# A change to a kernel

A Trainium2 kernel in Tile for eight cores. Each change is traced through the code before it is run; then its result is given, and at the end why.

## The inputs

From the reference program:

~~~python
D_MODEL = 1024
BATCH = 1
SEQ = 1024
DEPTH = 1
GRID_W = 64
CTX_LEN = 256
CHUNK = 64
EPS = 1e-6
NEG_BIG = -1e30
ML_HEADS = 4
ML_QK = D_MODEL // 8
ML_V = D_MODEL // 4
GLA_HEADS = 4
GLA_QK = D_MODEL // 8
GLA_V = D_MODEL // 4
GLA_RANK = 16
GLA_TAU = 16.0
CONV_K = 3
N_GROUPS = 4
EXPERTS_PER_GROUP = 4
N_EXPERTS = N_GROUPS * EXPERTS_PER_GROUP
TOP_K = 2
D_EXPERT = D_MODEL // 2
MOE_BLOCK = 128
ML_QK_W = ML_HEADS * ML_QK
ML_V_W = ML_HEADS * ML_V
GLA_QK_W = GLA_HEADS * GLA_QK
GLA_V_W = GLA_HEADS * GLA_V
IN_SIZES = (ML_QK_W, ML_QK_W, ML_V_W, ML_V_W, 4 * ML_HEADS,
            GLA_QK_W, GLA_QK_W, GLA_V_W, GLA_V_W, 2 * GLA_RANK,
            D_MODEL, D_MODEL)
IN_WIDTH = sum(IN_SIZES)
kernel_name = 'hybrid_mlstm_gla_hmoe_dit'
_drawn_inputs = setup_float32
def setup_float32(seed: int = 0) -> dict:
    key = jax.random.key(0)
    ks = jax.random.split(key, 26)
    def nrm(k, shape, scale):
        return jax.random.normal(k, shape, jnp.float32) * scale
    L = DEPTH
    d = D_MODEL
    inv = d ** -0.5
    gate_offset = jnp.array([0.0, 3.0], jnp.float32)[None, None, :, None]
    return {
        'x': nrm(ks[0], (BATCH, SEQ, d), 1.0),
        'c': nrm(ks[1], (BATCH, d), 1.0),
        'ctx': nrm(ks[2], (BATCH, CTX_LEN, d), 1.0),
        'c_ctx': nrm(ks[3], (d,), 1.0),
        'w_mod': nrm(ks[4], (L, d, 6 * d), 0.5 * inv),
        'b_mod': nrm(ks[5], (L, 6 * d), 0.01),
        'g_norm1': 1.0 + nrm(ks[6], (L, d), 0.1),
        'w_in': nrm(ks[7], (L, d, IN_WIDTH), inv),
        'ml_conv': nrm(ks[8], (L, CONV_K, CONV_K, 2 * ML_QK_W), 1.0 / CONV_K),
        'ml_conv_b': nrm(ks[9], (L, 2 * ML_QK_W), 0.01),
        'b_mgate': (nrm(ks[10], (L, 2, 2, ML_HEADS), 0.1) + gate_offset).reshape(L, 4 * ML_HEADS),
        'ml_norm': 1.0 + nrm(ks[11], (L, ML_V_W), 0.1),
        'gla_w2': nrm(ks[12], (L, 2, GLA_RANK, GLA_QK_W), GLA_RANK ** -0.5),
        'gla_b2': nrm(ks[13], (L, 2, GLA_QK_W), 0.01),
        'gla_norm': 1.0 + nrm(ks[14], (L, GLA_V_W), 0.1),
        'w_proj_m': nrm(ks[15], (L, ML_V_W, d), ML_V_W ** -0.5),
        'w_proj_g': nrm(ks[16], (L, GLA_V_W, d), GLA_V_W ** -0.5),
        'w_out': nrm(ks[17], (L, d, d), inv),
        'g_norm2': 1.0 + nrm(ks[18], (L, d), 0.1),
        'w_grp': nrm(ks[19], (L, d, N_GROUPS), inv),
        'b_grp': nrm(ks[20], (L, N_GROUPS), 0.01),
        'w_rexp': nrm(ks[21], (L, d, N_EXPERTS), inv),
        'b_rexp': nrm(ks[22], (L, N_EXPERTS), 0.01),
        'w_up': nrm(ks[23], (L, N_EXPERTS, d, 2 * D_EXPERT), inv),
        'w_down': nrm(ks[24], (L, N_EXPERTS, D_EXPERT, d), D_EXPERT ** -0.5),
        'g_final': 1.0 + nrm(ks[25], (d,), 0.1),
    }
def setup_float32(seed=0):
    import zlib
    import numpy as np
    out = dict(_drawn_inputs(seed))
    spreads = {}
    factors = {'ctx': 4.483,
     'c_ctx': 6.714,
     'b_mod': 4.567,
     'ml_conv_b': 23.532,
     'ml_norm': 4.913,
     'gla_w2': 2.827,
     'gla_b2': 27.295,
     'gla_norm': 4.153,
     'b_grp': 36.402,
     'b_rexp': 33.886}
    for name, (base, spread) in spreads.items():
        noise = np.random.default_rng([zlib.crc32(name.encode()), seed]).standard_normal(out[name].shape)
        drawn = base * np.exp(spread * noise) if base else spread * noise
        out[name] = __import__('jax').numpy.asarray(drawn.astype(out[name].dtype))
    for name, factor in factors.items():
        out[name] = (out[name] * factor).astype(out[name].dtype)
    return out
def setup_inputs():
    return {k: jnp.asarray(v).astype(jnp.bfloat16) for k, v in setup_float32(0).items()}
~~~

## The kernel

This version passes the check below. Parts that the changes do not touch are left out, as marked.

~~~python
import math
import concourse.bass as bass
from concourse import mybir
from concourse.kernels.custom_comms.mesh import tile_mesh_allgather_device, tile_mesh_alltoall_device, tile_mesh_reducescatter_device
F32 = mybir.dt.float32
BF = mybir.dt.bfloat16
ACT = mybir.ActivationFunctionType
ALU = mybir.AluOpType
AX = mybir.AxisListType
ds = bass.ds
GROUPS = [list(range(8))]
EPS = 1e-6
QSCALE = 128.0 ** -0.5
# ... lines 14 to 16 left out
def kernel(tc, ins, outs):
    nc = tc.nc
    V, S, G, T, Y = nc.vector, nc.scalar, nc.gpsimd, nc.tensor, nc.sync
# ... lines 20 to 28 left out
    def bc(ap, n):
        return ap.unsqueeze(ap.ndim if hasattr(ap, "ndim") else len(ap.shape)).to_broadcast(list(ap.shape) + [n])
    from contextlib import ExitStack
    with ExitStack() as es:
        cst = es.enter_context(tc.sbuf_pool(name="cst", bufs=1))
        big = es.enter_context(tc.sbuf_pool(name="big", bufs=1))
        es1 = ExitStack()
        hw = es.enter_context(tc.sbuf_pool(name="hw", bufs=1))
        psA = es.enter_context(tc.psum_pool(name="psA", bufs=4))
        psB = es.enter_context(tc.psum_pool(name="psB", bufs=2))
        psC = es.enter_context(tc.psum_pool(name="psC", bufs=2))
        def pa(shape, dt=F32):
            return psA.tile(shape, dt, name="pa")
        def pb(shape, dt=F32):
            return psB.tile(shape, dt, name="pb")
        def pc(shape, dt=F32):
            return psC.tile(shape, dt, name="pc")
        early = es1.enter_context(tc.sbuf_pool(name="early", bufs=1))
# ... lines 47 to 55 left out
        S.dma_start(out=xc[:], in_=ins["ctx"][0][ds(pid * 32, 32), :])
# ... lines 57 to 59 left out
        S.dma_start(out=rows[16:24, :], in_=ins["g_norm1"][0, :].rearrange("(k p) -> k p", p=128))
        cb = ins["ml_conv_b"][0, :].rearrange("(j n) -> j n", j=2)
        cw = ins["ml_conv"][0].rearrange("a b n -> (a b) n")
        G.dma_start(out=rows[30:32, :], in_=cb[:, ds(hd * 128, 128)])
        G.dma_start(out=rows[32:41, :], in_=cw[:, ds(hd * 128, 128)])
        G.dma_start(out=rows[41:50, :], in_=cw[:, ds(hd * 128 + 512, 128)])
        G.dma_start(out=rows[50:52, :], in_=ins["gla_b2"][0][:, ds(hd * 128, 128)])
# ... lines 67 to 96 left out
        def late_loads():
            S.copy(out=wout[0:1, 0, 0:1], in_=vsb[0:1, 4, 0:1])
            Y.dma_start(out=wout[:], in_=ins["w_out"][0].rearrange("(k p) n -> p k n", p=128))
            Y.dma_start(out=wr[:, :, 0:4], in_=ins["w_grp"][0].rearrange("(k p) n -> p k n", p=128))
            Y.dma_start(out=wr[:, :, 4:20], in_=ins["w_rexp"][0].rearrange("(k p) n -> p k n", p=128))
            Y.dma_start(out=br[:, 0:4], in_=ins["b_grp"][0:1, :].to_broadcast([128, 4]))
            Y.dma_start(out=br[:, 4:20], in_=ins["b_rexp"][0:1, :].to_broadcast([128, 16]))
            Y.dma_start(out=g2b[:], in_=ins["g_norm2"][0:1, :].to_broadcast([128, 1024]))
            Y.dma_start(out=gfb[:], in_=ins["g_final"][:].unsqueeze(0).to_broadcast([128, 1024]))
            Y.dma_start(out=ydram[:, :].rearrange("(p c) (a d) -> p (c a) d", p=128, d=256), in_=zrow[:].unsqueeze(1).to_broadcast([128, 32, 256]))
            for g_ in range(4):
                Y.dma_start(out=wdn[:, g_, :, :], in_=dn_src[g_, ds(jx, 1), ds(hf, 1), :, :, :].squeeze(1).squeeze(0))
# ... lines 109 to 111 left out
        G.affine_select(out=idf[:], in_=onesf[:], pattern=[[1, 128]], compare_op=ALU.is_equal, fill=0.0, base=0, channel_multiplier=-1)
        idb = cst.tile([128, 128], BF, name="idb")
        V.tensor_copy(out=idb[:], in_=idf[:])
# ... lines 115 to 119 left out
        G.affine_select(out=utri[:], in_=oneb[:], pattern=[[1, 128]], compare_op=ALU.is_gt, fill=0.0, base=0, channel_multiplier=-1)
# ... lines 121 to 132 left out
        pcols = pb([128, 64], BF)
        T.transpose(pcols[:, 0:52], rows[:, :], idb[0:52, 0:52])
        cols = cst.tile([128, 64], F32, name="cols")
        V.tensor_copy(out=cols[:, 0:52], in_=pcols[:, 0:52])
        cth = cst.tile([128, 16], F32, name="cth")
        S.activation(out=cth[:], in_=cols[:, 0:16], func=ACT.Tanh, scale=0.5)
        V.scalar_tensor_tensor(out=cth[:], in0=cth[:], scalar=1.0, in1=cols[:, 0:16], op0=ALU.add, op1=ALU.mult)
        cs = cst.tile([128, 2, 8], BF, name="cs")
        V.tensor_scalar(out=cs[:].rearrange("p a b -> p (a b)"), in0=cth[:], scalar1=0.5, scalar2=None, op0=ALU.mult)
# ... lines 142 to 146 left out
        V.scalar_tensor_tensor(out=xn[:], in0=xo[:], scalar=1.0, in1=xo[:], op0=ALU.mult, op1=ALU.mult, accum_out=ss[:, 0:1])
        V.scalar_tensor_tensor(out=cn[:], in0=xc[:], scalar=1.0, in1=xc[:], op0=ALU.mult, op1=ALU.mult, accum_out=ss[0:32, 1:2])
# ... lines 149 to 152 left out
        pt = pa([128, 8, 128], BF)
        for k in range(8):
            T.transpose(pt[:, k, :], xn[:, k * 128:(k + 1) * 128], idb[:])
        V.tensor_copy(out=hsend[:, :, 0:128], in_=pt[:])
        pt = pa([128, 8, 32], BF)
        for k in range(8):
            T.transpose(pt[:, k, :], cn[:, k * 128:(k + 1) * 128], idb[0:32, 0:32])
        V.tensor_copy(out=hsend[:, :, 128:160], in_=pt[:])
        hT0 = early.tile([128, 8, 8, 160], BF, name="hT0")
        tile_mesh_allgather_device(tc, hT0[:].rearrange("p r k t -> p r (k t)"), hsend[:].rearrange("p k t -> p (k t)"), "R p f -> S p R f", replica_groups=GROUPS, stream="h")
        def mod_part(wm, nv):
            pm = pb([128, 2, 2])
# ... lines 165 to 171 left out
        V.tensor_tensor(out=mine1[:], in0=pm[:], in1=bc(cols[:, 24:26], 2), op=ALU.add)
# ... lines 173 to 175 left out
        for v in range(2):
            V.tensor_copy(out=sh1[:, v, :].rearrange("p (r b) -> p r b", b=2), in_=ev1[:, 0:4, :].rearrange("p r (b v) -> p r b v", v=2)[:, :, :, v])
            V.scalar_tensor_tensor(out=A1[:, v, :].rearrange("p (r b) -> p r b", b=2), in0=ev1[:, 4:8, :].rearrange("p r (b v) -> p r b v", v=2)[:, :, :, v],
                                   scalar=1.0, in1=cols[:, 16:24].rearrange("p (r b) -> p r b", b=2), op0=ALU.add, op1=ALU.mult)
        hT = hw.tile([128, 8, 1280], BF, name="hT")
        for k in range(8):
            ox, ix = hT[:, k, 256:1280].rearrange("p (r t) -> p r t", t=128), hT0[:, :, k, 0:128]
            oc, ic = hT[:, k, 0:256].rearrange("p (r t) -> p r t", t=32), hT0[:, :, k, 128:160]
            V.tensor_scalar(out=ox, in0=ix, scalar1=A1[:, 0, k:k + 1], scalar2=sh1[:, 0, k:k + 1], op0=ALU.mult, op1=ALU.add)
            S.activation(out=oc, in_=ic, func=ACT.Identity, scale=A1[:, 1, k:k + 1], bias=sh1[:, 1, k:k + 1])
        dbg("hT", hT[:])
        V.tensor_copy(out=W[0:1, 0, 256:257], in_=hT0[0:1, 0, 0, 0:1])
        load_W2()
        mine2 = cst.tile([128, 2, 2], F32, name="mine2")
        ev2 = cst.tile([128, 8, 4], F32, name="ev2")
        SEG = [(0, 256), (256, 512), (768, 512)]
        vsb = big.tile([128, 10, 260], BF, name="vsb")
        G.memset(vsb[:, :, 256:260], 1.0)
        gate = big.tile([128, 8, 256], BF, name="gate")
        pay = big.tile([128, 8, 512], BF, name="pay")
        rcv = big.tile([128, 8, 512], BF, name="rcv")
        hss = cst.tile([128, 2, 8], F32, name="hss")
        wmod2 = pay[:].rearrange("p c n -> p (c n)").rearrange("p (a k n) -> p a k n", a=2, k=8)
        for p in range(2):
            Y.dma_start(out=wmod2[:, p, :, :], in_=wm_src[:, :, ds(pid * 256 + (p + 1) * 2048, 256)])
        def mod2():
            for p in range(2):
                pm = mod_part(wmod2[:, p, :, :], 1)
                V.tensor_tensor(out=mine2[:, p, :], in0=pm[:, :, 0], in1=cols[:, 26 + 2 * p:28 + 2 * p], op=ALU.add)
        es1.close()
        def proj_T(lhs, si):
            s0, sn = SEG[si]
            pt = pa([128, 512])
            for k in range(8):
                l = lhs(k)
                T.matmul(pt[0:l.shape[-1], 0:sn], lhsT=l, rhs=hT[:, k, s0:s0 + sn], start=(k == 0), stop=(k == 7))
            return pt
        def proj_vo(c):
            pt = pa([128, 512])
            n = 256 if c < 2 else 512
            for k in range(8):
                T.matmul(pt[:, 0:n], lhsT=hT[:, k, c * 128:(c + 1) * 128], rhs=W[:, k, 256:256 + n], start=(k == 0), stop=(k == 7))
            S.copy(out=vsb[:, c, 0:256], in_=pt[:, 0:256])
            return pt
        def proj_mg(c):
            pt = pa([128, 512])
            for k in range(8):
                T.matmul(pt[:, 0:256], lhsT=hT[:, k, (c + 2) * 128:(c + 3) * 128], rhs=W[:, k, 800:1056], start=(k == 0), stop=(k == 7))
            S.activation(out=pay[:, c, 256:512], in_=pt[:, 0:256], func=ACT.Tanh, scale=0.5)
        wpm = hT[:].rearrange("p k t -> p (k t)")[:, 0:8192].rearrange("p (k n) -> p k n", n=1024)
        wpg = W[:].rearrange("p k t -> p (k t)")[:, 0:8192].rearrange("p (k n) -> p k n", n=1024)
# ... lines 227 to 235 stand in the diff
            y = aw.tile([128, 256], BF, name="yrow")
            V.scalar_tensor_tensor(out=y[:], in0=h, scalar=hss[:, 1, c:c + 1], in1=gate[:, c, :], op0=ALU.mult, op1=ALU.mult)
            return y
        def fin_send(c, y):
            pt = pb([128, 2, 128], BF)
            for b in range(2):
                T.transpose(pt[:, b, :], y[:, b * 128:(b + 1) * 128], idb[:])
# ... lines 243 to 257 stand in the diff
            with ar as ar, aw as aw:
                nrm = ar.tile([128, 256], BF, name="nrm")
                Y.dma_start(out=nrm[:], in_=ins["ml_norm"][0:1, ds(hd * 256, 256)].to_broadcast([128, 256]))
                for r, off in enumerate([0, 8, 4, 12]):
                    V.tensor_copy(out=wx[:, :, 32 * r:32 * r + 1], in_=W[:, :, ds(hd + 768 + off, 1)])
                nrh = ar.tile([128, 256], BF, name="nrh")
                V.tensor_scalar(out=nrh[:], in0=nrm[:], scalar1=0.5, scalar2=None, op0=ALU.mult)
                qkx = [qkp[:, j, 0:1188].rearrange("p (r c) -> p r c", c=66) for j in range(2)]
                qkc = qkp[:, 1, 1188:1446]
                dgs = ar.tile([128, 18, 128], BF, name="dgs")
                for i in range(18):
                    V.tensor_scalar(out=dgs[:, i, :], in0=idb[:], scalar1=cols[:, 32 + i:33 + i], scalar2=None, op0=ALU.mult)
                gi = ar.tile([33, 1280], F32, name="gi")
                lf = ar.tile([33, 1280], F32, name="lf")
                af = ar.tile([33, 1280], F32, name="af")
                Fc = ar.tile([33, 1280], F32, name="Fc")
                M = ar.tile([33, 1280], F32, name="M")
                R = ar.tile([97, 1280], F32, name="R")
                for t_ in (gi, lf, af, R):
                    G.memset(t_[:], 0.0)
                def scan_pos(s0, sn):
                    return (256 - s0 - sn) if s0 < 256 else (256 + 1280 - s0 - sn)
                def bview(row, s0, sn):
                    p0 = scan_pos(s0, sn)
                    return row[32:33, p0:p0 + sn][:, ::-1]
                for si, (s0, sn) in enumerate(SEG):
                    pt = proj_T(lambda k: wx[:, k, :], si)
                    V.tensor_scalar(out=gi[0:1, s0:s0 + sn], in0=pt[0:1, 0:sn], scalar1=bg[0:1, :], scalar2=None, op0=ALU.add)
                    V.tensor_scalar(out=bview(gi, s0, sn), in0=pt[32:33, 0:sn], scalar1=bg[32:33, :], scalar2=None, op0=ALU.add)
                    S.activation(out=af[0:1, s0:s0 + sn], in_=pt[64:65, 0:sn], func=ACT.Abs, bias=bg[64:65, :])
                    S.activation(out=bview(af, s0, sn), in_=pt[96:97, 0:sn], func=ACT.Abs, bias=bg[96:97, :])
                    V.tensor_scalar(out=lf[0:1, s0:s0 + sn], in0=pt[64:65, 0:sn], scalar1=bg[64:65, :], scalar2=0.0, op0=ALU.add, op1=ALU.min)
                    V.tensor_scalar(out=bview(lf, s0, sn), in0=pt[96:97, 0:sn], scalar1=bg[96:97, :], scalar2=0.0, op0=ALU.add, op1=ALU.min)
                S.activation(out=af[:], in_=af[:], func=ACT.Exp, scale=-1.0)
                S.activation(out=af[:], in_=af[:], func=ACT.Ln, bias=1.0)
                V.tensor_tensor_scan(Fc[:], lf[:], af[:], 0.0, ALU.add, ALU.subtract)
                g = gi
                V.tensor_tensor(out=g[:], in0=gi[:], in1=Fc[:], op=ALU.subtract)
                V.tensor_tensor_scan(M[:], g[:], g[:], NEG, ALU.max, ALU.max)
                wu = lf
                V.tensor_tensor(out=wu[:].rearrange("p (c t) -> p c t", t=128), in0=g[:].rearrange("p (c t) -> p c t", t=128),
                                in1=M[:].rearrange("p (c t) -> p c t", t=128)[:, :, 127:128].to_broadcast([33, 10, 128]), op=ALU.subtract)
                enm = af
                V.tensor_tensor(out=enm[:], in0=Fc[:], in1=M[:], op=ALU.add)
                V.tensor_scalar(out=enm[:], in0=enm[:], scalar1=-88.0, scalar2=None, op0=ALU.max)
                G.tensor_copy(out=R[0:1, :], in_=g[0:1, :])
                for s0, sn in ((0, 256), (256, 1024)):
                    V.tensor_copy(out=R[32:33, s0:s0 + sn], in_=bview(g, s0, sn))
                S.activation(out=R[64:65, :], in_=wu[0:1, :], func=ACT.Exp)
                for s0, sn in ((0, 256), (256, 1024)):
                    S.activation(out=R[96:97, s0:s0 + sn], in_=bview(wu, s0, sn), func=ACT.Exp)
                S.activation(out=Fc[0:1, :], in_=enm[0:1, :], func=ACT.Exp, scale=-1.0)
                for s0, sn in ((0, 256), (256, 1024)):
                    S.activation(out=Fc[32:33, s0:s0 + sn], in_=bview(enm, s0, sn), func=ACT.Exp, scale=-1.0)
# ... lines 312 to 318 left out
                qk = ar.tile([128, 2, 1280], BF, name="qk")
                for j in range(2):
                    for si, (s0, sn) in enumerate(SEG):
                        if si == 0 and j == 0:
                            continue
                        pt = pa([128, 512])
                        if si == 0:
                            for dx in range(3):
                                T.matmul(pt[:, 0:256], lhsT=dgs[:, j * 9 + 3 + dx, :], rhs=qkc[:, dx:dx + 256], start=(dx == 0), stop=(dx == 2))
                        else:
                            r0 = 8 * (si - 1)
                            for dy in range(3):
                                for dx in range(3):
                                    i = dy * 3 + dx
                                    T.matmul(pt[:].rearrange("p (r c) -> p r c", c=64), lhsT=dgs[:, j * 9 + i, :], rhs=qkx[j][:, r0 + dy:r0 + dy + 8, dx:dx + 64], start=(i == 0), stop=(i == 8))
                        S.activation(out=qk[:, j, s0:s0 + sn], in_=pt[:, 0:sn], func=ACT.Silu, bias=cols[:, 30 + j:31 + j])
                colt = {nm: ar.tile([128, 2, 10], F32, name="col" + nm) for nm in ("g", "wu", "enm")}
                for q in range(3):
                    cc_ = range(4 * q, min(4 * q + 4, 10))
                    pt = pa([128, 4, 97])
                    for i, c in enumerate(cc_):
                        T.transpose(pt[:, i, :], R[:, c * 128:(c + 1) * 128], idf[0:97, 0:97])
                    for nm, r0 in (("g", 0), ("wu", 64)):
                        for d in range(2):
                            V.tensor_copy(out=colt[nm][:, d, 4 * q:4 * q + len(cc_)], in_=pt[:, 0:len(cc_), r0 + 32 * d])
                pt = pa([128, 10, 33])
                for c in range(10):
                    T.transpose(pt[:, c, :], Fc[:, c * 128:(c + 1) * 128], idf[0:33, 0:33])
                for d in range(2):
                    V.tensor_copy(out=colt["enm"][:, d, :], in_=pt[:, :, 32 * d])
                lnq = ar.tile([128, 1], F32, name="lnq")
                G.memset(lnq[:], math.log(QSCALE))
                ends = ar.tile([128, 2, 10], F32, name="ends")
                prev = ar.tile([128, 2, 10], F32, name="prev")
                dec = ar.tile([128, 2, 10], F32, name="dec")
                D = ar.tile([128, 2, 8, 128], BF, name="D")
                wq = ar.tile([128, 2, 8, 128], BF, name="wq")
                for d in range(2):
                    r = 32 * d
                    e = 127 if d == 0 else 0
                    pts = []
                    for si, (s0, sn) in enumerate(SEG):
                        pt = pa([128, 512])
                        T.matmul(pt[:, 0:sn], lhsT=onesf[r:r + 1, :], rhs=(M[0:1, s0:s0 + sn] if d == 0 else bview(M, s0, sn)), start=True, stop=True)
                        pts.append(pt)
                        V.tensor_copy(out=ends[:, d, s0 // 128:(s0 + sn) // 128], in_=pt[:, 0:sn].rearrange("p (c t) -> p c t", t=128)[:, :, e])
                    if d == 0:
                        V.tensor_copy(out=prev[:, 0, 1:10], in_=ends[:, 0, 0:9])
                        V.tensor_copy(out=prev[:, 0, 0:1], in_=ends[:, 0, 0:1])
                    else:
                        V.tensor_copy(out=prev[:, 1, 0:9], in_=ends[:, 1, 1:10])
                        V.tensor_copy(out=prev[:, 1, 9:10], in_=ends[:, 1, 0:1])
                        V.tensor_copy(out=prev[:, 1, 1:2], in_=ends[:, 1, 1:2])
                    V.tensor_tensor(out=dec[:, d, :], in0=prev[:, d, :], in1=ends[:, d, :], op=ALU.subtract)
                    for hf in range(2):
                        ps3 = pts[1 + hf][:].rearrange("p (c t) -> p c t", t=128)
                        aD = aw.tile([128, 4, 128], F32, name="aD")
                        V.tensor_tensor(out=aD[:], in0=bc(colt["g"][:, d, 2 + 4 * hf:6 + 4 * hf], 128), in1=ps3, op=ALU.subtract)
                        sg_ = 1 if d == 0 else -1
                        G.affine_select(out=aD[:], in_=aD[:], pattern=[[0, 4], [sg_, 128]], compare_op=ALU.is_ge, fill=NEG, base=0, channel_multiplier=-sg_)
                        S.activation(out=D[:, d, 4 * hf:4 * hf + 4, :], in_=aD[:], func=ACT.Exp)
                        aW = aw.tile([128, 4, 128], F32, name="aW")
                        V.tensor_tensor(out=aW[:], in0=bc(prev[:, d, 2 + 4 * hf:6 + 4 * hf], 128), in1=ps3, op=ALU.subtract)
                        S.activation(out=wq[:, d, 4 * hf:4 * hf + 4, :], in_=aW[:], func=ACT.Exp, bias=lnq[:])
                S.activation(out=dec[:], in_=dec[:], func=ACT.Exp)
                dbg("ml_qk", qk[:])
                kw = ar.tile([128, 2, 10, 128], BF, name="kw")
                for (c0, cn) in ((0, 2), (2, 8)):
                    pt = pb([128, 8, 128], BF)
                    for c in range(cn):
                        T.transpose(pt[:, c, :], qk[:, 1, (c0 + c) * 128:(c0 + c + 1) * 128], idb[:])
                    for d in range(2):
                        V.tensor_tensor(out=kw[:, d, c0:c0 + cn, :], in0=pt[:, 0:cn, :], in1=bc(colt["wu"][:, d, c0:c0 + cn], 128), op=ALU.mult)
# ... lines 392 to 403 stand in the diff
                        V.scalar_tensor_tensor(out=gate[:, c - 2, :], in0=tg[:], scalar=1.0, in1=nrh[:], op0=ALU.add, op1=ALU.mult)
# ... lines 405 to 411 stand in the diff
                        T.matmul(pt[:], lhsT=kw[:, d, j, :], rhs=vsb[:, j, 0:257], start=True, stop=True)
                        if i == 0:
                            V.tensor_copy(out=Cs[:, d, :], in_=pt[:])
                        else:
# ... lines 416 to 450 stand in the diff
            ar = tc.sbuf_pool(name="garm", bufs=1)
            aw = tc.sbuf_pool(name="garmw", bufs=3)
            with ar as ar, aw as aw:
                nrm = ar.tile([128, 256], BF, name="gnrm")
                Y.dma_start(out=nrm[:], in_=ins["gla_norm"][0:1, ds(hd * 256, 256)].to_broadcast([128, 256]))
                w2p = ar.tile([32, 2, 128], BF, name="w2p")
                G.memset(w2p[:], 0.0)
                for d in range(2):
                    Y.dma_start(out=w2p[16 * d:16 * d + 16, d, :], in_=ins["gla_w2"][0, d][:, ds(hd * 128, 128)])
                lrT = ar.tile([32, 1280], BF, name="lrT")
                for si, (s0, sn) in enumerate(SEG):
                    pt = proj_T(lambda k: W[:, k, 768:800], si)
                    S.copy(out=lrT[:, s0:s0 + sn], in_=pt[0:32, 0:sn])
                nrh = ar.tile([128, 256], BF, name="nrh")
                V.tensor_scalar(out=nrh[:], in0=nrm[:], scalar1=0.5, scalar2=None, op0=ALU.mult)
                ob = ar.tile([128, 128], BF, name="ob")
                G.memset(ob[:], 1.0)
                bdm = ar.tile([128, 4, 32], BF, name="bdm")
                G.affine_select(out=bdm[:], in_=ob[:].rearrange("p (a b) -> p a b", b=32), pattern=[[-32, 4], [0, 32]], compare_op=ALU.is_ge, fill=0.0, base=0, channel_multiplier=1)
                G.affine_select(out=bdm[:], in_=bdm[:], pattern=[[32, 4], [0, 32]], compare_op=ALU.is_ge, fill=0.0, base=31, channel_multiplier=-1)
                msk = ar.tile([128, 2, 128], BF, name="msk")
                bflat = bdm[:].rearrange("p a b -> p (a b)")
                G.affine_select(out=msk[:, 0, :], in_=bflat, pattern=[[1, 128]], compare_op=ALU.is_ge, fill=0.0, base=0, channel_multiplier=-1)
                G.affine_select(out=msk[:, 1, :], in_=bflat, pattern=[[-1, 128]], compare_op=ALU.is_ge, fill=0.0, base=0, channel_multiplier=1)
                rmask = ar.tile([128, 2, 4, 128], BF, name="rmask")
                G.memset(rmask[:], 1.0)
                G.memset(rmask[:, 0, :, 0:1], 0.0)
                G.memset(rmask[:, 1, :, 127:128], 0.0)
                qt = ar.tile([128, 2, 8, 128], BF, name="qt")
                qh = ar.tile([128, 2, 8, 128], BF, name="qh")
                kh = ar.tile([128, 2, 8, 128], BF, name="kh")
                qo = ar.tile([128, 2, 8, 128], BF, name="qo")
                kk = ar.tile([128, 2, 3, 8, 128], BF, name="kk")
                G.memset(kk[:], 0.0)
                G.memset(qo[:], 0.0)
                kn = ar.tile([128, 2, 10, 128], BF, name="kn")
                dec = ar.tile([128, 2, 10], F32, name="gdec")
                b = ar.tile([128, 1280], F32, name="gb")
                qkf = qkp[:].rearrange("p a b -> p (a b)")
                qs = qkf[:, 0:1024].rearrange("p (c t) -> p c t", t=128)
                ks = qkf[:, 1024:2304].rearrange("p (c t) -> p c t", t=128)
                I16 = 1.0 / 16
                mns, abs_ = [], []
                for d in range(2):
                    mn = aw.tile([128, 1280], F32, name="mn", tag="f", bufs=4)
                    ab = aw.tile([128, 1280], F32, name="ab", tag="f", bufs=4)
                    mns.append(mn)
                    abs_.append(ab)
                    for (s0, sn) in SEG:
                        pt = pa([128, 512])
                        T.matmul(pt[:, 0:sn], lhsT=w2p[:, d, :], rhs=lrT[:, s0:s0 + sn], start=True, stop=True)
                        S.activation(out=ab[:, s0:s0 + sn], in_=pt[:, 0:sn], func=ACT.Abs, bias=cols[:, 50 + d:51 + d])
                        V.tensor_scalar(out=mn[:, s0:s0 + sn], in0=pt[:, 0:sn], scalar1=cols[:, 50 + d:51 + d], scalar2=0.0, op0=ALU.add, op1=ALU.min)
                    S.activation(out=ab[:], in_=ab[:], func=ACT.Exp, scale=-1.0)
                onec = ar.tile([128, 1], F32, name="onec")
                S.activation(out=onec[:], in_=abs_[1][:, 0:1], func=ACT.Copy, scale=0.0, bias=1.0)
                for d in range(2):
                    S.activation(out=abs_[d][:], in_=abs_[d][:], func=ACT.Ln, bias=onec[:])
                for si in (1, 2):
                    pt = proj_T(lambda k: W[:, k, 0:128], si)
                    S.activation(out=qs[:, 4 * si - 4:4 * si, :], in_=pt[:].rearrange("p (c t) -> p c t", t=128), func=ACT.Copy, scale=QSCALE)
# ... lines 512 to 514 left out
                for c in range(10):
                    pt = proj_vo(c)
                    if c == 4:
                        late_loads()
                    if c == 8:
                        mod2()
                    if c >= 2:
                        tg = aw.tile([128, 256], BF, name="gtg")
                        S.activation(out=tg[:], in_=pt[:, 256:512], func=ACT.Tanh, scale=0.5)
                        V.scalar_tensor_tensor(out=tg[:], in0=tg[:], scalar=1.0, in1=pt[:, 256:512], op0=ALU.add, op1=ALU.mult)
                        G.tensor_tensor(out=gate[:, c - 2, :], in0=tg[:], in1=nrh[:], op=ALU.mult)
                for d in range(2):
                    mn, ab = mns[d], abs_[d]
                    V.tensor_tensor(out=mn[:], in0=mn[:], in1=ab[:], op=ALU.subtract)
                    for (s0, sn) in SEG:
                        rm = rmask[:, d, 0:sn // 128, :].rearrange("p a b -> p (a b)")
                        if d == 0:
                            V.tensor_tensor_scan(b[:, s0:s0 + sn], rm, mn[:, s0:s0 + sn], 0.0, ALU.mult, ALU.add)
                        else:
                            V.tensor_tensor_scan(b[:, s0:s0 + sn][:, ::-1], rm[:, ::-1], mn[:, s0:s0 + sn][:, ::-1], 0.0, ALU.mult, ALU.add)
                    dbg("gla_b%d" % d, b[:])
                    b3 = b[:].rearrange("p (c t) -> p c t", t=128)
                    bx = b3[:, 2:10, :]
                    e = 127 if d == 0 else 0
                    S.activation(out=dec[:, d, :], in_=b3[:, :, e], func=ACT.Exp, scale=I16)
                    E = aw.tile([128, 8, 128], BF, name="E", tag="h", bufs=3)
                    S.activation(out=E[:], in_=bx, func=ACT.Exp, scale=I16)
                    V.tensor_tensor(out=qt[:, d, :, :], in0=qs, in1=E[:], op=ALU.mult)
                    t1 = aw.tile([128, 10, 128], F32, name="t1", tag="f", bufs=4)
                    V.tensor_tensor(out=t1[:], in0=b3[:, :, e:e + 1].to_broadcast([128, 10, 128]), in1=b3, op=ALU.subtract)
                    Ek = aw.tile([128, 10, 128], BF, name="Ek", tag="h", bufs=3)
                    S.activation(out=Ek[:], in_=t1[:], func=ACT.Exp, scale=I16)
                    V.tensor_tensor(out=Ek[:], in0=Ek[:], in1=ks, op=ALU.mult)
                    for (c0, cn) in ((0, 2), (2, 8)):
                        pt = pb([128, 8, 128], BF)
                        for c in range(cn):
                            T.transpose(pt[:, c, :], Ek[:, c0 + c, :], idb[:])
                        S.copy(out=kn[:, d, c0:c0 + cn, :], in_=pt[:, 0:cn, :])
                    mid = 15 if d == 0 else 16
                    bs = b[:, 256:1280].rearrange("p (u t) -> p u t", t=32)
                    t2 = aw.tile([128, 8, 128], F32, name="t2", tag="f", bufs=4)
                    t2f = t2[:].rearrange("p a b -> p (a b)")
                    V.tensor_tensor(out=t2f.rearrange("p (u t) -> p u t", t=32), in0=bs, in1=bs[:, :, mid:mid + 1].to_broadcast([128, 32, 32]), op=ALU.subtract)
                    V.tensor_scalar(out=t2f, in0=t2f, scalar1=640.0, scalar2=-640.0, op0=ALU.min, op1=ALU.max)
                    E1 = aw.tile([128, 8, 128], BF, name="E1", tag="h", bufs=3)
                    S.activation(out=E1[:], in_=t2[:], func=ACT.Exp, scale=I16)
                    V.tensor_tensor(out=qh[:, d, :, :], in0=qs, in1=E1[:], op=ALU.mult)
                    E2 = aw.tile([128, 8, 128], BF, name="E2", tag="h", bufs=3)
                    S.activation(out=E2[:], in_=t2[:], func=ACT.Exp, scale=-I16)
                    V.tensor_tensor(out=kh[:, d, :, :], in0=ks[:, 2:10, :], in1=E2[:], op=ALU.mult)
                    for n in range(3):
                        if d == 0:
                            ts, rc, k0, k1 = n + 1, 32 * (n + 1) - 1, 0, 32 * (n + 1)
                        else:
# ... lines 569 to 581 stand in the diff
                Cb = ar.tile([128, 2, 8, 256], BF, name="gCb")
                orders = [list(range(10)), [1, 0] + list(range(9, 1, -1))]
                Cs = ar.tile([128, 2, 256], F32, name="gCs")
                for i in range(9):
                    for d in range(2):
                        j, nx = orders[d][i], orders[d][i + 1]
                        pt = pc([128, 257])
                        T.matmul(pt[:, 0:256], lhsT=kn[:, d, j, :], rhs=vsb[:, j, 0:256], start=True, stop=True)
                        if i == 0:
                            V.tensor_copy(out=Cs[:, d, :], in_=pt[:, 0:256])
                        else:
                            V.scalar_tensor_tensor(out=Cs[:, d, :], in0=Cs[:, d, :], scalar=dec[:, d, j:j + 1], in1=pt[:, 0:256], op0=ALU.mult, op1=ALU.add)
                        if nx >= 2:
                            S.copy(out=Cb[:, d, nx - 2, :], in_=Cs[:, d, :])
                    if i < 8:
                        proj_mg(i)
                load_proj()
                def scores(c):
                    sd = pa([128, 2, 128])
                    for d in range(2):
                        T.matmul(sd[:, d, :], lhsT=kh[:, d, c, :], rhs=qh[:, d, c, :], start=True, stop=True)
                    so = pb([128, 128])
                    for ts in range(4):
                        o = so[:, 32 * ts:32 * ts + 32]
                        mms = []
                        if ts >= 1:
                            mms.append((0, ts - 1))
                        if ts <= 2:
                            mms.append((1, ts))
                        for i, (d, n) in enumerate(mms):
                            T.matmul(o, lhsT=kk[:, d, n, c, :], rhs=qo[:, d, c, 32 * ts:32 * ts + 32], start=(i == 0), stop=(i == len(mms) - 1))
                    pm_ = aw.tile([128, 2, 128], F32, name="pm_")
                    V.tensor_tensor(out=pm_[:], in0=sd[:], in1=msk[:], op=ALU.mult)
                    V.tensor_tensor(out=pm_[:, 0, :], in0=pm_[:, 0, :], in1=so[:], op=ALU.add)
                    P = aw.tile([128, 128], BF, name="gP")
                    G.tensor_tensor(out=P[:], in0=pm_[:, 0, :], in1=pm_[:, 1, :], op=ALU.add)
                    return P
                Ps = {0: scores(0)}
                def stage_h(c):
                    if c < 7:
                        Ps[c + 1] = scores(c + 1)
                    nm = pa([128, 256])
                    T.matmul(nm[:], lhsT=Ps[c][:], rhs=vsb[:, 2 + c, 0:256], start=True, stop=False)
                    T.matmul(nm[:], lhsT=qt[:, 0, c, :], rhs=Cb[:, 0, c, :], start=False, stop=False)
                    T.matmul(nm[:], lhsT=qt[:, 1, c, :], rhs=Cb[:, 1, c, :], start=False, stop=True)
                    return nm[:]
                out_loop(stage_h, aw)
        ccm = tc.collective(replica_groups=GROUPS, shared_outs=[rcv[:], ev2[:]], sems=2)
        cca = ccm.__enter__()
        with tc.If(pid < 4) as cmp:
            mlstm()
        with cmp.Else():
            gla()
        post = es.enter_context(tc.sbuf_pool(name="post", bufs=1))
        wk = es.enter_context(tc.sbuf_pool(name="wk2", bufs=2))
        dbg("pay", pay[:])
        inc = cca.remote_dma_broadcast_einops(rcv[:], pay[:], remote_sem=cca.sems[0], rearrange="R P S F -> S P R F")
# ... lines 639 to 643 left out
        V.tensor_copy(out=wup[0:1, :, 0, :].rearrange("p g (s c) -> p g s c", s=2)[:, :, :, 0], in_=rcv[0:1, 0, 0:8].rearrange("p (g s) -> p g s", s=2))
# ... lines 645 to 647 left out
        def transpose_rows(src, dst, nblk):
            for b0 in range(0, nblk, 8):
                pt = pb([128, 8, 128], BF)
# ... lines 651 to 655 left out
        for n in range(2):
            o = slice(n * 512, (n + 1) * 512)
            p1 = pa([128, 512])
            for k in range(8):
                T.matmul(p1[:], lhsT=rcv[:, k // 2, (k % 2) * 128:(k % 2 + 1) * 128], rhs=wpm[:, k, o], start=(k == 0), stop=(k == 7))
            p2 = pa([128, 512])
# ... lines 662 to 669 left out
        V.tensor_copy(out=ev2b[:], in_=ev2[:])
        gt1h = gate[:].rearrange("p a b -> p (a b)")[:, 0:1024]
        sh2b = vsb[:].rearrange("p a b -> p (a b)")[:, 0:1024]
        A2b = vsb[:].rearrange("p a b -> p (a b)")[:, 1024:2048]
        gt2b = gate[:].rearrange("p a b -> p (a b)")[:, 1024:2048]
        for which, (p, r0, dst) in enumerate([(0, 0, gt1h), (0, 4, sh2b), (1, 0, A2b), (1, 4, gt2b)]):
            for half in range(2):
                pt = pa([128, 512])
                for kk in range(4):
                    k = half * 4 + kk
                    col = ev2b[:, r0 + k // 2, p * 2 + k % 2:p * 2 + k % 2 + 1]
                    T.matmul(pt[:, kk * 128:(kk + 1) * 128], lhsT=col.to_broadcast([128, 128]), rhs=idb[:], start=True, stop=True)
                o = dst[:, half * 512:(half + 1) * 512]
                if which == 0:
                    S.activation(out=o, in_=pt[:], func=ACT.Copy, scale=0.5)
# ... lines 685 to 699 left out
        for n in range(2):
            o = slice(n * 512, (n + 1) * 512)
            p1 = pa([128, 512])
# ... lines 703 to 709 left out
        V.tensor_tensor(out=st2[:, 2:3], in0=st2[:, 0:1], in1=st2[:, 1:2], op=ALU.add)
        V.tensor_scalar(out=st2[:, 2:3], in0=st2[:, 2:3], scalar1=1.0 / 1024, scalar2=EPS, op0=ALU.mult, op1=ALU.add)
        G.tensor_tensor(out=st2[:, 3:4], in0=st2[:, 2:3], in1=mhalf[:, 0:1], op=ALU.pow)
        h2 = post.tile([128, 1024], BF, name="h2", tag="h2")
        for n in range(2):
            o = slice(n * 512, (n + 1) * 512)
# ... lines 716 to 723 left out
        plg = pb([128, 20])
# ... lines 725 to 727 left out
        V.tensor_tensor(out=lg[:], in0=plg[:], in1=br[:], op=ALU.add)
# ... lines 729 to 734 left out
        V.tensor_reduce(out=gm, in_=lg[:, 0:4], axis=AX.X, op=ALU.max)
        V.tensor_scalar(out=eg, in0=lg[:, 0:4], scalar1=gm, scalar2=None, op0=ALU.subtract)
        ohg = rt[:, 8:12]
        V.tensor_scalar(out=ohg, in0=eg, scalar1=0.0, scalar2=None, op0=ALU.is_ge)
        S.activation(out=eg, in_=eg, func=ACT.Exp, accum_out=gs)
        V.tensor_tensor(out=ohg, in0=ohg, in1=desc4[:, 0:4], op=ALU.mult)
        V.tensor_reduce(out=rt[:, 2:3], in_=ohg, axis=AX.X, op=ALU.max)
        V.tensor_scalar(out=ohg, in0=ohg, scalar1=rt[:, 2:3], scalar2=None, op0=ALU.is_equal)
        off = rt[:, 12:16]
        V.tensor_scalar(out=off, in0=ohg, scalar1=1e30, scalar2=-1e30, op0=ALU.mult, op1=ALU.add)
        le = rt[:, 16:32]
        V.tensor_tensor(out=le.rearrange("p (g e) -> p g e", e=4), in0=lg[:, 4:20].rearrange("p (g e) -> p g e", e=4), in1=bc(off, 4), op=ALU.add)
# ... lines 747 to 754 left out
        V.scalar_tensor_tensor(out=le2, in0=oh1, scalar=-2e30, in1=le, op0=ALU.mult, op1=ALU.add)
        first_max(le2, m2, oh2, rt[:, 35:36])
        V.tensor_tensor(out=rt[:, 36:37], in0=m2, in1=m1, op=ALU.subtract)
        S.activation(out=rt[:, 37:38], in_=rt[:, 36:37], func=ACT.Exp)
        V.scalar_tensor_tensor(out=rt[:, 38:39], in0=rt[:, 37:38], scalar=1.0, in1=gs, op0=ALU.add, op1=ALU.mult)
        V.reciprocal(out=rt[:, 39:40], in_=rt[:, 38:39])
        V.tensor_tensor(out=rt[:, 40:41], in0=rt[:, 39:40], in1=rt[:, 37:38], op=ALU.mult)
        wts = rt[:, 96:112]
        V.tensor_scalar(out=wts, in0=oh1, scalar1=rt[:, 39:40], scalar2=None, op0=ALU.mult)
        V.scalar_tensor_tensor(out=wts16[:], in0=oh2, scalar=rt[:, 40:41], in1=wts, op0=ALU.mult, op1=ALU.add)
# ... lines 765 to 771 left out
        V.tensor_copy(out=wj[:], in_=wall[:].rearrange("p r (g j) -> p r g j", j=4)[:, :, :, ds(jx, 1)].squeeze(3))
        mk = post.tile([128, 8, 4], F32, name="mk")
        V.tensor_scalar(out=mk[:], in0=wj[:], scalar1=0.0, scalar2=None, op0=ALU.is_gt)
        mkb = post.tile([128, 8, 4], BF, name="mkb")
        V.tensor_copy(out=mkb[:], in_=mk[:])
        mkf = mkb[:].rearrange("p c g -> p (c g)")
        prk = pb([128, 2, 32])
# ... lines 779 to 781 left out
        V.tensor_copy(out=tot[:], in_=prk[:, 1, :].rearrange("p (c g) -> p g c", g=4))
# ... lines 783 to 785 left out
        V.tensor_tensor(out=nbt[:], in0=inc[:, :, 7:8].to_broadcast([128, 4, 8]), in1=thr[:].unsqueeze(1).to_broadcast([128, 4, 8]), op=ALU.is_gt)
        nb = post.tile([128, 3, 4], F32, name="nb")
        V.tensor_reduce(out=nb[:, 0, :], in_=nbt[:], axis=AX.X, op=ALU.add)
        V.tensor_tensor_scan(nb[:, 1, :], onesf[:, 0:4], nb[:, 0, :], 0.0, ALU.mult, ALU.add)
        V.tensor_tensor(out=nb[:, 2, :], in0=nb[:, 1, :], in1=nb[:, 0, :], op=ALU.subtract)
        gbf = post.tile([1, NB, 4], F32, name="gbf")
        V.tensor_tensor(out=gbf[:], in0=nb[0:1, 1, :].unsqueeze(1).to_broadcast([1, NB, 4]), in1=bc(iob[0:1, 0:NB], 4), op=ALU.is_le)
        gbr = post.tile([1, 16], F32, name="gbr")
        V.tensor_reduce(out=gbr[:, 0:NB], in_=gbf[:], axis=AX.X, op=ALU.add)
        V.tensor_scalar(out=gbr[:, 0:NB], in0=gbr[:, 0:NB], scalar1=3.0, scalar2=None, op0=ALU.min)
        V.tensor_copy(out=gbr[:, NB:NB + 1], in_=nb[0:1, 1, 3:4])
        gbi = post.tile([1, 16], I32, name="gbi")
        V.tensor_copy(out=gbi[:, 0:NB + 1], in_=gbr[:, 0:NB + 1])
        ex = post.tile([128, 4, 8], F32, name="ex")
        V.tensor_tensor(out=ex[:], in0=inc[:], in1=tot[:], op=ALU.subtract)
        V.scalar_tensor_tensor(out=ex[:], in0=bc(nb[:, 2, :], 8), scalar=128.0, in1=ex[:], op0=ALU.mult, op1=ALU.add)
        V.tensor_tensor(out=ex[:], in0=ex[:], in1=prk[:, 0, :].rearrange("p (c g) -> p g c", g=4), op=ALU.add)
        V.tensor_tensor(out=ex[:], in0=ex[:], in1=mk[:].rearrange("p c g -> p g c"), op=ALU.mult)
        pos = post.tile([128, 4, 8], F32, name="pos")
        V.tensor_reduce(out=pos[:, 0, :], in_=ex[:].rearrange("p g c -> p c g"), axis=AX.X, op=ALU.add)
        V.tensor_reduce(out=pos[:, 1, :], in_=mk[:], axis=AX.X, op=ALU.add)
        V.tensor_reduce(out=pos[:, 2, :], in_=wj[:], axis=AX.X, op=ALU.add)
        posi = post.tile([128, 3, 8], I32, name="posi")
        V.tensor_copy(out=posi[:, 0, :], in_=pos[:, 0, :])
        V.tensor_single_scalar(out=posi[:, 1, :], in_=posi[:, 0, :], scalar=7, op=ALU.arith_shift_right)
        V.tensor_single_scalar(out=posi[:, 2, :], in_=posi[:, 0, :], scalar=127, op=ALU.bitwise_and)
        bsl = post.tile([128, 2, 8], F32, name="bsl")
        V.tensor_copy(out=bsl[:], in_=posi[:, 1:3, :])
# ... lines 814 to 817 left out
        V.tensor_tensor(out=ohb[:, :, 3, :], in0=iob[:, 0:NB].unsqueeze(1).to_broadcast([128, 8, NB]), in1=bc(bsl[:, 0, :], NB), op=ALU.is_equal)
# ... lines 819 to 822 left out
        plist = pb([128, 4, NB])
# ... lines 824 to 842 left out
        def blk_in(xg):
            xgT = wk.tile([128, 8, 128], BF, name="xgT")
            pt = pb([128, 8, 128], BF)
# ... lines 846 to 850 left out
        def blk_up(b_, xgT, gv):
            pu = pa([128, 512])
# ... lines 853 to 859 left out
        def blk_act(ac):
            pt2 = pb([128, 2, 128], BF)
# ... lines 862 to 866 left out
        def blk_down(b_, acT, gv):
            yb = wk.tile([128, 1024], BF, name="yb")
            for n in range(2):
                py = pc([128, 512])
# ... lines 871 to 901 left out
        for n in range(2):
            o = slice(n * 512, (n + 1) * 512)
            py = pa([128, 512])
# ... lines 905 to 919 left out
~~~

## The check

Each version is built for the chip and then run in the instruction-level simulator with its race detector on. The run must end, and the outputs must be finite and agree with the reference within bounds. A version can fail by a data race, a semaphore race, a deadlock, NaN or inf, wrong values, a read of memory that it has not written, or a refusal by the build. The simulator fills memory that was never written with NaN and refuses most reads of bytes that still belong to an earlier tile. Tile gives a tile its slot at its first write; tiles of one tag take their slots in the order in which the code first writes them, while other ready work may be reordered; a deadlock over slots is found when the kernel is built. The race detector takes semaphore waits and drains, with what follows from them, as order. Queue order serves between TensorE's matmuls and transposes, except in the row-tile case below; on another engine it does not order a compute instruction's write after an earlier compute instruction's read, whatever the distance. It also counts as data races, when nothing orders them, two engines on one PSUM bank and 32-partition quadrant, reads included; two matmuls from different row tiles of one tiling mode into one bank and quadrant; and two Pool instructions in which different Q7 cores both read or both write the same 16 partitions, the cores being counted from each operand's start partition. A wait on an engine's compute instruction covers its earlier compute instructions. Most reads of SBUF or PSUM bytes last written under another tensor's name are refused, padding included.

## Change 1, to the kernel above

~~~diff
--- before.py
+++ after.py
@@ -227,9 +227,10 @@
         def load_proj():
             Y.dma_start(out=wpm, in_=ins["w_proj_m"][0].rearrange("(k p) n -> p k n", p=128))
             Y.dma_start(out=wpg, in_=ins["w_proj_g"][0].rearrange("(k p) n -> p k n", p=128))
-        def fin_norm(c, h, aw):
+        def fin_sq(c, h, aw):
             jk = aw.tile([128, 256], BF, name="jk2", bufs=1)
             S.activation(out=jk[:], in_=h, func=ACT.Square, accum_out=hss[:, 0, c:c + 1])
+        def fin_rs(c):
             V.tensor_scalar(out=hss[:, 1, c:c + 1], in0=hss[:, 0, c:c + 1], scalar1=1.0 / 256, scalar2=EPS, op0=ALU.mult, op1=ALU.add)
             G.tensor_tensor(out=hss[:, 1, c:c + 1], in0=hss[:, 1, c:c + 1], in1=mhalf[:, 0:1], op=ALU.pow)
         def fin_gate(c, h, aw):
@@ -243,15 +244,17 @@
             S.copy(out=pay[:, c, 0:256].rearrange("p (b t) -> p b t", t=128), in_=pt[:])
         def out_loop(stage_h, aw):
             hs, ys = {}, {}
-            for t in range(8 + 2):
+            for t in range(8 + 3):
                 if t < 8:
                     hs[t] = stage_h(t)
+                if 2 <= t < 10:
+                    ys[t - 2] = fin_gate(t - 2, hs[t - 2], aw)
+                if t < 8:
+                    fin_sq(t, hs[t], aw)
                 if 1 <= t < 9:
-                    ys[t - 1] = fin_gate(t - 1, hs[t - 1], aw)
-                if t < 8:
-                    fin_norm(t, hs[t], aw)
-                if t >= 2:
-                    fin_send(t - 2, ys[t - 2])
+                    fin_rs(t - 1)
+                if t >= 3:
+                    fin_send(t - 3, ys[t - 3])
         def mlstm():
             ar = tc.sbuf_pool(name="arm", bufs=1)
             aw = tc.sbuf_pool(name="armw", bufs=3)
@@ -392,12 +395,17 @@
                 qw = wq
                 for d in range(2):
                     V.tensor_tensor(out=qw[:, d, :, :], in0=qk[:, 0, 256:1280].rearrange("p (c t) -> p c t", t=128), in1=wq[:, d, :, :], op=ALU.mult)
-                for c in range(10):
+                P = dgs[:].rearrange("p a b -> p (a b)")[:, 0:2048].rearrange("p (d c t) -> p d c t", d=2, c=8)
+                for h_ in range(2):
+                    sp = pb([128, 4, 128])
+                    for i in range(4):
+                        c = 4 * h_ + i
+                        cs_ = slice((2 + c) * 128, (3 + c) * 128)
+                        T.matmul(sp[:, i, :], lhsT=qk[:, 1, cs_], rhs=qk[:, 0, cs_], start=True, stop=True)
+                    for d in range(2):
+                        V.scalar_tensor_tensor(out=P[:, d, 4 * h_:4 * h_ + 4, :], in0=sp[:], scalar=QSCALE, in1=D[:, d, 4 * h_:4 * h_ + 4, :], op0=ALU.mult, op1=ALU.mult)
+                def vo(c):
                     pt = proj_vo(c)
-                    if c == 4:
-                        late_loads()
-                    if c == 8:
-                        mod2()
                     if c >= 2:
                         tg = aw.tile([128, 256], BF, name="tg")
                         S.activation(out=tg[:], in_=pt[:, 256:512], func=ACT.Tanh, scale=0.5)
@@ -405,7 +413,19 @@
                 Cb = ar.tile([128, 2, 8, 257], BF, name="Cb")
                 orders = [list(range(10)), [1, 0] + list(range(9, 1, -1))]
                 Cs = ar.tile([128, 2, 257], F32, name="Cs")
+                vorder = [0, 1, 2, 9, 3, 8, 4, 7, 5, 6]
+                vo(0)
+                vo(1)
                 for i in range(9):
+                    if 2 <= 2 * i + 2 < 10:
+                        vo(vorder[2 * i + 2])
+                        vo(vorder[2 * i + 3])
+                    if i == 1:
+                        late_loads()
+                    if i == 3:
+                        mod2()
+                    if i >= 4:
+                        proj_mg(i - 4)
                     for d in range(2):
                         j, nx = orders[d][i], orders[d][i + 1]
                         pt = pc([128, 257])
@@ -416,35 +436,27 @@
                             V.scalar_tensor_tensor(out=Cs[:, d, :], in0=Cs[:, d, :], scalar=dec[:, d, j:j + 1], in1=pt[:], op0=ALU.mult, op1=ALU.add)
                         if nx >= 2:
                             S.copy(out=Cb[:, d, nx - 2, :], in_=Cs[:, d, :])
-                    if i < 8:
-                        proj_mg(i)
-                load_proj()
-                P = dgs[:].rearrange("p a b -> p (a b)")[:, 0:2048].rearrange("p (d c t) -> p d c t", d=2, c=8)
-                for h_ in range(2):
-                    sp = pb([128, 4, 128])
-                    for i in range(4):
-                        c = 4 * h_ + i
-                        cs_ = slice((2 + c) * 128, (3 + c) * 128)
-                        T.matmul(sp[:, i, :], lhsT=qk[:, 1, cs_], rhs=qk[:, 0, cs_], start=True, stop=True)
+                den = pc([128, 2, 8])
+                for c in range(8):
                     for d in range(2):
-                        V.scalar_tensor_tensor(out=P[:, d, 4 * h_:4 * h_ + 4, :], in0=sp[:], scalar=QSCALE, in1=D[:, d, 4 * h_:4 * h_ + 4, :], op0=ALU.mult, op1=ALU.mult)
+                        T.matmul(den[:, d, c:c + 1], lhsT=P[:, d, c, :], rhs=vsb[:, 2 + c, 256:257], start=True, stop=False)
+                        T.matmul(den[:, d, c:c + 1], lhsT=qw[:, d, c, :], rhs=Cb[:, d, c, 256:257], start=False, stop=True)
+                rd = ar.tile([128, 2, 8], F32, name="rd")
+                V.scalar_tensor_tensor(out=rd[:], in0=den[:], scalar=-1.0, in1=colt["enm"][:, :, 2:10], op0=ALU.mult, op1=ALU.max)
+                V.tensor_tensor(out=rd[:], in0=rd[:], in1=den[:], op=ALU.max)
+                V.reciprocal(out=rd[:], in_=rd[:])
                 def stage_h(c):
-                    hs = aw.tile([128, 256], F32, name="hs")
-                    rds, nms = [], []
+                    hs = aw.tile([128, 256], F32, name="hs", bufs=4)
+                    nm = pa([128, 2, 256])
                     for d in range(2):
-                        nm = pa([128, 257])
-                        T.matmul(nm[:], lhsT=P[:, d, c, :], rhs=vsb[:, 2 + c, 0:257], start=True, stop=False)
-                        T.matmul(nm[:], lhsT=qw[:, d, c, :], rhs=Cb[:, d, c, :], start=False, stop=True)
-                        nms.append(nm)
-                        rds.append(aw.tile([128, 1], F32, name="rd%d" % d))
-                    for nm, rd, d in zip(nms, rds, range(2)):
-                        V.tensor_scalar(out=rd[:], in0=nm[:, 256:257], scalar1=-1.0, scalar2=colt["enm"][:, d, 2 + c:3 + c], op0=ALU.mult, op1=ALU.max)
-                    for nm, rd in zip(nms, rds):
-                        V.tensor_tensor(out=rd[:], in0=rd[:], in1=nm[:, 256:257], op=ALU.max)
-                    for nm, rd in zip(nms, rds):
-                        V.reciprocal(out=rd[:], in_=rd[:])
-                    S.activation(out=hs[:], in_=nms[0][:, 0:256], func=ACT.Copy, scale=rds[0][:])
-                    V.scalar_tensor_tensor(out=hs[:], in0=nms[1][:, 0:256], scalar=rds[1][:], in1=hs[:], op0=ALU.mult, op1=ALU.add)
+                        T.matmul(nm[:, d, :], lhsT=P[:, d, c, :], rhs=vsb[:, 2 + c, 0:256], start=True, stop=False)
+                        T.matmul(nm[:, d, :], lhsT=qw[:, d, c, :], rhs=Cb[:, d, c, 0:256], start=False, stop=True)
+                    if c < 3:
+                        proj_mg(5 + c)
+                    if c == 3:
+                        load_proj()
+                    S.activation(out=hs[:], in_=nm[:, 0, :], func=ACT.Copy, scale=rd[:, 0, c:c + 1])
+                    V.scalar_tensor_tensor(out=hs[:], in0=nm[:, 1, :], scalar=rd[:, 1, c:c + 1], in1=hs[:], op0=ALU.mult, op1=ALU.add)
                     return hs[:]
                 out_loop(stage_h, aw)
         def gla():
@@ -569,13 +581,13 @@
                             ts, rc, k0, k1 = n, 32 * (n + 1), 32 * (n + 1), 128
                         ref = bx[:, :, rc:rc + 1]
                         tq = aw.tile([128, 8, 32], F32, name="tq", tag="f", bufs=4)
-                        V.tensor_tensor(out=tq[:], in0=bx[:, :, 32 * ts:32 * ts + 32], in1=ref.to_broadcast([128, 8, 32]), op=ALU.subtract)
+                        G.tensor_tensor(out=tq[:], in0=bx[:, :, 32 * ts:32 * ts + 32], in1=ref.to_broadcast([128, 8, 32]), op=ALU.subtract)
                         Eq = aw.tile([128, 8, 32], BF, name="Eq", tag="h", bufs=3)
                         S.activation(out=Eq[:], in_=tq[:], func=ACT.Exp, scale=I16)
                         V.tensor_tensor(out=qo[:, d, :, 32 * ts:32 * ts + 32], in0=qs[:, :, 32 * ts:32 * ts + 32], in1=Eq[:], op=ALU.mult)
                         w = k1 - k0
                         tk = aw.tile([128, 8, 96], F32, name="tk", tag="f", bufs=4)
-                        V.tensor_tensor(out=tk[:, :, 0:w], in0=ref.to_broadcast([128, 8, w]), in1=bx[:, :, k0:k1], op=ALU.subtract)
+                        G.tensor_tensor(out=tk[:, :, 0:w], in0=ref.to_broadcast([128, 8, w]), in1=bx[:, :, k0:k1], op=ALU.subtract)
                         Ekk = aw.tile([128, 8, 96], BF, name="Ekk", tag="h", bufs=3)
                         S.activation(out=Ekk[:, :, 0:w], in_=tk[:, :, 0:w], func=ACT.Exp, scale=I16)
                         V.tensor_tensor(out=kk[:, d, n, :, k0:k1], in0=ks[:, 2:10, k0:k1], in1=Ekk[:, :, 0:w], op=ALU.mult)
~~~

### Trace

1. The diff, hunk by hunk.
 - `fin_norm` is split into `fin_sq` (ScalarE square, `hss[:, 0, c]`) and `fin_rs` (VectorE and Pool, `hss[:, 1, c]`).
 - `out_loop` goes from 10 to 11 trips: gate lags by 2, send by 3.
 - mLSTM: the P block (pb tag, `dgs` alias) moves ahead of the projections; the loop over `proj_vo` becomes `vo(c)`, and its `late_loads()` and `mod2()` calls leave it.
 - State loop: `vorder` interleaves `vo`; `late_loads()` at i == 1, `mod2()` at i == 3, `proj_mg(i - 4)` from i == 4.
 - A `den` tile (pc tag) and `rd` replace per-chunk denominators; `stage_h` uses one pa bank for both directions, `hs` gets bufs=4, `proj_mg(5..7)` and `load_proj` move into stages 0 to 3.
 - GLA: two VectorE subtractions, into `tq` and `tk`, become Pool subtractions.

2. `fin_sq` and `fin_rs`. At t=0: stage 0, fin_sq(0). At t=1: stage 1, fin_sq(1), fin_rs(0). At t=2: stage 2, fin_gate(0), fin_sq(2), fin_rs(1). At t=9: fin_gate(7), no square, no fin_rs (t < 9 ends it at fin_rs(7) on t=8), fin_send(6). At t=10: fin_send(7). Every `hss[:, 1, c]` is produced one trip before its gate, and every `ys` entry one trip before its send. The index ranges hold.

3. Does the longer lag of `hs` jam the pa tag (4 slots) in GLA, where `stage_h` returns PSUM? The first writes run sd0, sd1, nm0, sd2, nm1, sd3, nm2. At nm2 the held tiles are nm0 and nm1; sd3 frees after the `pm_` multiply. In the steady state nm(t-2), nm(t-1), sd(t+1) and nm(t) make four, which is the slot count. Gate t-2 needs only nm(t-2), `hss[:, 1, t-2]` and `gate`, none of them behind nm(t), so even a strict rotation can release nm(t-2). There is no cycle. `yrow` has three buffers for at most two live rows.

4. In mLSTM, `hs` at t=2 has copies 0, 1 and 2 alive, so bufs=4 suffices. pa carries one nm plus a `proj_mg` tile per stage, each released by a ScalarE or VectorE read in the same stage.

5. The moved P block. `P` covers 2048 of the 2304 elements of `dgs`, whose last readers are the convolution matmuls. These stand earlier in the code, and the qk results that P needs come from them. `sp` is 4 × 128 × 4 = 2048 bytes, one bank. `D` is written for both directions and all eight chunks before this point. The multiply takes one PSUM input and one SBUF input. Nothing is left open here.

6. Accumulation in `nm[128, 2, 256]`: exactly 2048 bytes, two groups in one bank. The Trainium skill (PSUM page) states that a first matmul clears the bits of the whole bank but not the data. The d=0 group issues start and stop before the d=1 group starts, so d=0 only loses bits after it is finished. `den` has sixteen one-column groups, also each closed before the next starts. All sixteen columns are written before `rd` reads them, and `vsb[:, 2 + c, 256:257]` comes from the memset of 1.0. `colt["enm"][:, :, 2:10]` is [128, 2, 8], matching `den`. The arithmetic equals the former max(-x, enm), max x, reciprocal.

7. `vo` order, with `vorder = [0, 1, 2, 9, 3, 8, 4, 7, 5, 6]`. Before the loop: 0, 1. i=0: indices 2 and 3, so chunks 2 and 9. i=1: 3 and 8. i=2: 4 and 7. i=3: 5 and 6. At i=4, 2i+2 = 10 fails the test. State step i reads `vsb[:, j]`: i=0 needs 0 and 1; i=1 needs 1 and 0; i=2 needs 2 and 9; i=3 needs 3 and 8; i=4 needs 4 and 7; i=5 needs 5 and 6. Each is at least one trip ahead, so the recurrence reads written rows.

8. Who else reads `vsb` inside this loop? `late_loads` begins with `S.copy(out=wout[0:1, 0, 0:1], in_=vsb[0:1, 4, 0:1])`, row 0, chunk 4, column 0. Its value is discarded by the following `wout` DMA, but the read itself is a real instruction. Before the change the call stood behind `if c == 4:` after `proj_vo(4)`, which had just run `S.copy(out=vsb[:, c, 0:256], in_=pt[:, 0:256])` with c = 4. GLA still has that form, so its read closes.

9. In the new mLSTM, the call sits at i == 1, after `vo(3)` and `vo(8)`. Chunks projected by then: 0, 1, 2, 9, 3, 8. Chunk 4 comes at i=2. Is column 0 of chunk 4 written some other way? The printed initial write is `G.memset(vsb[:, :, 256:260], 1.0)`, which covers only columns 256 to 259 of each chunk. `sh2b` and `A2b` write `vsb` only after the branch. No printed line supplies `vsb[0, 4, 0]` under that name. The tile already holds its slot through the memset, so the read builds; what it meets is NaN fill or bytes of an older tensor. The later `vo(4)` cannot help: with the read earlier in program order, the dependency runs from the read to that write, so the scheduler must keep the read first.

10. `mod2` at i == 3 reads `wmod2`, an alias of `pay`; `proj_mg(0)`, which writes `pay[:, 0, 256:512]`, comes at i == 4. `proj_mg` covers 0 to 4 for i = 4..8 and 5 to 7 in stages 0 to 2. `load_proj` at stage 3 overwrites `hT` and `W` after the last of these. The order holds.

11. GLA subtractions on Pool: operands `bx`, `ref`, `tq`, `tk` are all SBUF float32, on partitions 0 to 127, each core on its own sixteen. The producers of `b` are VectorE scans and the consumers of `tq` and `tk` ScalarE exponentials, so cross-engine waits apply. No PSUM operand appears, so the PSUM bar on Pool does not apply.

12. Weighing. The pipelining, banks, slots and Pool operands close. The read in `late_loads` at i == 1 does not: on cores 0 to 3 it precedes the first write of column 0 of chunk 4 on every schedule. The corrupted element in `wout` is later overwritten by the DMA, so values would survive; the unwritten read itself is the expected first failure. A NaN report from that copy is the nearer alternative.

Verdict before the run: it reads memory that it has not written, or goes out of bounds (chance of passing: 5 in 100).

### Result

The version read memory that it had not written, or went out of bounds.

~~~text
concourse.bass_interp.WorkerFailure: Worker process crashed during simulation: 1 (exit code 1), 2 (exit code 1), 3 (exit code 1), 4 (exit code 1)
Worker 1 raised RuntimeError: Attempt to read data for sbuf tensor vsb_293 (id: 48) accessed memory that's uninitialized
(The other workers' errors are in this exception's `raised`, and on stderr.)
~~~

## Trying a fix

Steps 8 and 9 found it: `vsb_293` in worker 1's error is `vsb`, read at chunk 4 by `late_loads()` at `i == 1`, before `vo(4)`. The call must follow `vo(4)`, so it moves to `i == 2`; GLA's shared use of the function stays untouched.

~~~diff
--- before.py
+++ after.py
@@ -421,5 +421,5 @@
                         vo(vorder[2 * i + 2])
                         vo(vorder[2 * i + 3])
-                    if i == 1:
+                    if i == 2:
                         late_loads()
                     if i == 3:
~~~

At `i == 2` the calls `vo(4)` and `vo(7)` precede `late_loads()`, so `vsb[0:1, 4, 0:1]` has been written and the copy waits for it. `mod2()` still follows at `i == 3`. No tile, slot or byte is added. The remaining risk is a second fault, hidden so far by the crash, in the new `den`, the shared `nm` bank, the longer output loop or the Pool subtractions; none shows in the printed lines. Chance of passing: 85 in 100.

The patched version passed the check.

The run confirms that the order at `i == 2` passes with the rest of the change in place; it tests no hunk alone, and the patched version was not run on a chip. The patch cures the fault by calling `late_loads()` one trip later. "The call must follow `vo(4)`" holds as long as `late_loads` reads chunk 4; were it to read chunk 3, which both arms have projected by their calls, the call could stay at `i == 1`.

## Why change 1 failed

The rule that decides the case comes from the check's text: a version fails by "a read of memory that it has not written", whether or not the value read is used.

Before the change, `late_loads()` stood at `c == 4`, directly after `proj_vo(4)`; that order protected the copy.

Only the checker objects: on a chip the copied element would land in `wout`, which `Y.dma_start(out=wout[:], ...)` then overwrites in full, ordered by Tile as write after write. That is not run.

The trace in hindsight. The verdict before the run was right. Step 9 decided it, by listing the chunks projected at i == 1 and noting that the memset covers columns 256 to 259 only. Step 8 found the reading line, and step 12 rightly expected the unwritten read itself as the first failure, with NaN as the nearer alternative. Step 9 left open whether the bytes were "NaN fill or bytes of an older tensor"; the message's "uninitialized" reports unwritten memory. The patched version passes with the remaining changes in place, so that run shows no fault in what steps 3, 6 and 11 checked.

To carry over. When a loop's visiting order is permuted, recheck every helper called at a fixed trip for the chunk index it reads, even where its value is discarded as a mere ordering read.
